# A change to a kernel

A Trainium2 kernel in Tile for eight cores. Each change is traced through the code before it is run; then its result is given, and at the end why.

## The inputs

From the reference program:

~~~python
D_MODEL = 2048
BATCH = 1
SEQ = 256
DEPTH = 1
CHUNK = 64
LEFT_CHUNKS = 8
BAND = (LEFT_CHUNKS + 1) * CHUNK
MEM_LEN = 256
A_HEADS = 16
A_HEAD_DIM = 64
A_WIDTH = A_HEADS * A_HEAD_DIM
MAX_REL = 128
B_HEADS = 16
QK_NOPE = 128
QK_ROPE = 64
V_HEAD = 128
Q_LORA = 512
KV_LORA = 512
ROPE_THETA = 10000.0
B_WIDTH = B_HEADS * V_HEAD
Q_BLOCK = 128
X_HEADS = 4
X_HEAD_DIM = D_MODEL // X_HEADS
D_FF = 5504
N_BRANCH = 2
IN_SPLITS = (A_WIDTH, 2 * A_WIDTH, 3 * A_WIDTH, 3 * A_WIDTH + Q_LORA,
             3 * A_WIDTH + Q_LORA + KV_LORA + QK_ROPE)
IN_COLS = 3 * A_WIDTH + Q_LORA + KV_LORA + QK_ROPE + N_BRANCH * D_MODEL
ALPHA = (2.0 * DEPTH) ** 0.25
BETA = (8.0 * DEPTH) ** -0.25
LN_EPS = 1e-5
RMS_EPS = 1e-6
NEG_INF = -1e30
kernel_name = 'hybrid_chunked_mla_macaron_deepnorm'
~~~

The reference program's inputs, by name, type and shape, before any split over the cores:

~~~text
x: bfloat16 [1, 256, 2048]
mem: bfloat16 [1, 256, 2048]
ffn1_w_in: bfloat16 [1, 2048, 11008]
ffn1_w_out: bfloat16 [1, 5504, 2048]
ln_ffn1_g: bfloat16 [1, 2048]
ln_ffn1_b: bfloat16 [1, 2048]
w_in: bfloat16 [1, 2048, 8256]
gate_bias: bfloat16 [1, 4096]
rel_bias: bfloat16 [1, 16, 257]
q_a_norm: bfloat16 [1, 512]
w_q_b: bfloat16 [1, 512, 3072]
kv_a_norm: bfloat16 [1, 512]
w_kv_b: bfloat16 [1, 512, 4096]
w_o_a: bfloat16 [1, 1024, 2048]
w_o_b: bfloat16 [1, 2048, 2048]
w_out: bfloat16 [1, 2048, 2048]
ln_mix_g: bfloat16 [1, 2048]
ln_mix_b: bfloat16 [1, 2048]
mem_ln_g: bfloat16 [1, 2048]
mem_ln_b: bfloat16 [1, 2048]
w_xq: bfloat16 [1, 2048, 2048]
w_xkv: bfloat16 [1, 2048, 4096]
w_xo: bfloat16 [1, 2048, 2048]
ln_x_g: bfloat16 [1, 2048]
ln_x_b: bfloat16 [1, 2048]
ffn2_w_in: bfloat16 [1, 2048, 11008]
ffn2_w_out: bfloat16 [1, 5504, 2048]
ln_ffn2_g: bfloat16 [1, 2048]
ln_ffn2_b: bfloat16 [1, 2048]
~~~

## The kernel

This version passes the check below. Parts that the changes do not touch are left out, as marked.

~~~python
import numpy as np
import concourse.bass as bass
from concourse import mybir
BF = mybir.dt.bfloat16
F32 = mybir.dt.float32
F16 = mybir.dt.float16
I32 = mybir.dt.int32
ACT = mybir.ActivationFunctionType
ALU = mybir.AluOpType
AX = mybir.AxisListType
GROUPS = [list(range(8))]
ALL = ("core_a", "core_b", "hbm")
PAIRS = ("core_a", "core_b")
ALPHA = float(2.0 ** 0.25)
NEG = -1e30
D = 2048
def input_shard_spec():
    return {
        "ffn1_w_out": (None, ALL, None),
        "ffn2_w_out": (None, ALL, None),
        "rel_bias": (None, ALL, None),
        "w_q_b": (None, None, ALL),
# ... lines 23 to 30 left out
def _tables():
    inv = 1.0 / (10000.0 ** (np.arange(0, 64, 2, dtype=np.float32) / 64))
    ang = np.arange(256, dtype=np.float32)[:, None] * inv[None, :]
    cos, sin = np.cos(ang), np.sin(ang)
    rope = np.concatenate([cos, cos, -sin, sin], axis=1).astype(np.float32)
    p = np.arange(128)
    ident = np.eye(128, dtype=np.float32)
    flip = ident[::-1].copy()
    blk = (p[:, None] % 16 == p[None, :] % 16).astype(np.float32) / D
    return rope, np.concatenate([ident, flip, blk], axis=1)
def kernel(tc, ins, outs):
    nc = tc.nc
    out = outs[0]
    pe, act, dve, pool_e, sp = nc.tensor, nc.scalar, nc.vector, nc.gpsimd, nc.sync
    pid = sp.partition_id()
    rope_np, const_np = _tables()
    rope_d = nc.inline_tensor(rope_np, name="rope_tab")
    const_d = nc.inline_tensor(const_np, name="const_tab")
    window = []
    done = {}
    now = [0.0]
    dclk = [1.0]
    def arrive(key):
        done[key] = dclk[0] + 2.0
    def ld(dst, src):
        inst = sp.dma_start(out=dst, in_=src)
        w = 6 if len(window) < 24 else 2
        if len(window) >= w:
            tc.add_manual_dep(
                inst.ins,
                window[-w].ins.name,
                mybir.DependencyInfo(mybir.DependencyClass.Sync, mybir.DependencyReason.DATA),
                reason="load window",
            )
        window.append(inst)
        run_bytes = 2 * dst.shape[-1]
        slow = 1.0 if run_bytes >= 512 else 1.34 if run_bytes >= 256 else 1.8
        dclk[0] = max(dclk[0], now[0]) + float(np.prod(dst.shape)) * 2 / 330e3 * slow
        return inst
    with (
        tc.sbuf_pool(name="big", bufs=1) as wp,
        tc.sbuf_pool(name="rx", bufs=1) as rx,
        tc.sbuf_pool(name="cst", bufs=1) as cp,
        tc.sbuf_pool(name="tmp", bufs=2) as tp,
        tc.sbuf_pool(name="tmp1", bufs=1) as t1p,
        tc.psum_pool(name="acc", bufs=6) as pacc,
        tc.psum_pool(name="tps", bufs=2) as ptp,
        tc.tile_pool(name="dr", bufs=1, space=bass.MemoryType.DRAM) as drp,
    ):
        rs_rx = [rx.tile([128, 8, 258], F16, name=f"rs_rx{h}") for h in range(2)]
        h_all = [rx.tile([128, 8, 16, 16], F16, name=f"h_all{h}") for h in range(2)]
        lat_all = rs_rx
        o_all = [rx.tile([128, 8, 384], F16, name=f"o_all{h}") for h in range(2)]
        m_all = rx.tile([128, 8, 512], F16, name="m_all")
        f_rx = [m_all[:, :, bass.ts(h, 256)] for h in range(2)]
        h_lo = [o_all[h][:, :, 0:256] for h in range(2)]
        shared = [t[:] for t in (*rs_rx, *h_all, *o_all, m_all)]
        const_f = cp.tile([128, 384], F32, name="const_f")
        act.dma_start(out=const_f[:], in_=const_d[:, :])
        ident = cp.tile([128, 128], BF, name="ident")
        flip = cp.tile([128, 128], BF, name="flip")
        dve.tensor_copy(ident[:], const_f[:, 0:128])
        identh = cp.tile([128, 128], F16, name="identh")
# ... lines 94 to 97 left out
        xh = wp.tile([128, 2, D], BF, name="xh", tag="s8a")
        w1 = ins["ffn1_w_in"][0].rearrange("(k p) n -> p k n", p=128)
        w2 = ins["ffn2_w_in"][0].rearrange("(k p) n -> p k n", p=128)
        def ffn_in_tile(name, c, w, step=4):
            t = wp.tile([128, 4, 1392], BF, name=f"{name}{c}", tag=f"fi{c}")
            for kk in range(0, 4, step):
                ts = slice(kk, kk + step)
                ks = slice(4 * c + kk, 4 * c + kk + step)
                ld(t[:, ts, 0:704], w[:, ks, bass.ds(pid * 688, 704)])
                ld(t[:, ts, 704:752], w[:, ks, bass.ds(pid * 688 + 6144, 48)])
                ld(t[:, ts, 752:1392], w[:, ks, bass.ds(pid * 688 + 5504, 640)])
            return t
        def small(dst, src):
            dclk[0] += 0.25
            sp.dma_start(out=dst, in_=src)
        own_x = cp.tile([128, 2, 256], BF, name="own_x")
        own_m = cp.tile([128, 2, 256], BF, name="own_m")
        ln_gb = {}
        def load_gb(nm):
            t = cp.tile([128, 2, 256], BF, name=f"gb_{nm}")
            for i, c in enumerate(("g", "b")):
                v = ins[f"{nm}_{c}"][0]
                small(t[:, i, :], bass.AP(v.tensor, v.offset, [[256, 8], [0, 16], [1, 256]]))
            ln_gb[nm] = t
            pool_e.tensor_scalar(t[:, 0, :], t[:, 0, :], 0.0625, None, ALU.mult)
        gain_d = drp.tile([1024], BF, name="gain_d")
        lgb = cp.tile([128, 1], BF, name="lgb")
        lg = cp.tile([128, 1], F32, name="lg")
        gbias = cp.tile([128, 4], BF, name="gbias")
        gbh = cp.tile([128, 4], F32, name="gbh")
        ext = drp.tile([2, 384], BF, name="ext")
        rel = ins["rel_bias"][0]
        rel_s = cp.tile([2, 384], BF, name="rel_s")
        rel_f = cp.tile([2, 1], F32, name="rel_f")
        hank = cp.tile([128, 2, 2, 128], BF, name="hank")
        rope_t = cp.tile([128, 2, 128], F32, name="rope_t")
        def small0():
            for g in range(2):
                small(own_m[:, g, :], ins["mem"][0][bass.ts(g, 16), :].rearrange("t (c f) -> c t f", c=8))
            load_gb("mem_ln")
            arrive("small")
        def small1():
            small(rel_s[:, 0:257], rel[:, :])
            small(gain_d[0:512], ins["q_a_norm"][0])
            small(gain_d[512:1024], ins["kv_a_norm"][0])
            for i in range(2):
                small(
                    gbias[:, 2 * i : 2 * i + 2],
                    ins["gate_bias"][0][bass.ds(pid * 256 + 2048 * i, 256)].rearrange("(m p) -> p m", p=128),
                )
        def small2():
            for h in range(2):
                small(
                    own_x[:, h, :],
                    x[bass.ds(pid * 16 + 128 * h, 16), :].rearrange("t (c f) -> c t f", c=8),
                )
            small(lgb[:], gain_d[bass.ds(pid * 128, 128)].rearrange("(p o) -> p o", o=1))
            load_gb("ln_ffn1")
            dve.tensor_copy(lg[:], lgb[:])
            dve.tensor_scalar(gbh[:], gbias[:], 0.5, None, ALU.mult)
            dve.tensor_copy(rel_f[:], rel_s[:, 256:257])
            dve.tensor_scalar(rel_s[:, 257:384], rel_s[:, 129:256], 0.0, rel_f[:, 0:1], ALU.mult, ALU.add)
        def small3():
            small(ext[:], rel_s[:])
            load_gb("ln_mix")
        def small4():
            small(rope_t[:], rope_d[:, :].rearrange("(h p) f -> p h f", p=128))
            load_gb("ln_x")
            for hd in range(2):
                for far in range(2):
                    e = ext[hd : hd + 1, 0:128]
                    small(hank[:, hd, far, :], bass.AP(e.tensor, e.offset + 1 + 128 * far, [[1, 128], [1, 128]]))
            load_gb("ln_ffn2")
        w1i = []
        for c in range(4):
            for h in range(2):
                ld(xh[:, h, bass.ts(c, 512)], x[bass.ts(h, 128), bass.ts(c, 512)])
            w1i.append(ffn_in_tile("f1i", c, w1, 4 if c else 2))
            arrive(f"w1i{c}")
            (small0, small1, small2, small3)[c]()
        def up_slice(m):
            return slice(752 + 128 * m, 880 + 128 * m)
        fo_rem = cp.tile([128, D], BF, name="fo_rem")
        pool_e.memset(fo_rem[:], 0.0)
        def ffn_out_tiles(name):
            w = ins[name][0]
            tiles = []
            for k in range(5):
                t = wp.tile([128, D], BF, name=f"{name}{k}", tag=f"fo{k}")
                ld(t[:], w[bass.ts(k, 128), :])
                tiles.append(t)
            ld(fo_rem[0:48, :], w[640:688, :])
            return tiles + [fo_rem]
        w1o = ffn_out_tiles("ffn1_w_out")
        arrive("w1o")
        small4()
        xkv = ins["w_xkv"][0].rearrange("(k p) n -> p k n", p=128)
        wk = wp.tile([128, 16, 512], BF, name="wk", tag="s16")
        for q in range(4):
            ld(wk[:, bass.ts(q, 4), :], xkv[:, bass.ts(q, 4), bass.ds((pid // 2) * 512, 512)])
        arrive("wk")
        maskh = cp.tile([128, 128], BF, name="maskh")
        pool_e.memset(maskh[:], 0.0)
        pool_e.memset(maskh[0:64, 0:64], NEG)
        ones = cp.tile([128, 1], F32, name="ones")
        pool_e.memset(ones[:], 1.0)
        kaz, qaT, vaz, kpz, zg = [], [], [], [], []
        for h in range(2):
            t = cp.tile([128, 2, 128], F16, name=f"kaz{h}")
            pool_e.memset(t[:], 0.0)
            kaz.append(t)
            t = cp.tile([128, 2, 128], F16, name=f"vaz{h}")
            pool_e.memset(t[:], 0.0)
            vaz.append(t)
            qaT.append(cp.tile([128, 128], F16, name=f"qaT{h}"))
            kpz.append(cp.tile([128, 2, 128], F16, name=f"kpz{h}"))
            zg.append(cp.tile([128, 4, 128], F16, name=f"zg{h}"))
        def newton_rsqrt16(v, n, tag):
            y = tp.tile([128, n], F32, name="nw_y", tag=f"nw_y{tag}")
            dve.tensor_scalar(y[:].bitcast(I32), v.bitcast(I32), -0.5, 1597463007.0, ALU.mult, ALU.add)
            for off in (-3.0, -12.0):
                a = tp.tile([128, n], F32, name="nw_a", tag=f"nw_a{tag}")
                if n == 1:
                    dve.scalar_tensor_tensor(a[:], y[:], v, y[:], ALU.mult, ALU.mult)
                else:
                    dve.tensor_tensor(a[:], y[:], y[:], ALU.mult)
                    dve.tensor_tensor(a[:], a[:], v, ALU.mult)
                y2 = tp.tile([128, n], F32, name="nw_y", tag=f"nw_y{tag}")
# ... lines 226 to 228 left out
        def ln_core(tag, t, st, gb, dst, lo=None):
            junk = t1p.tile([128, 256], BF, name="ln_junk")
            act.activation(junk[:], t, ACT.Square, accum_out=st[:, 1:2])
            yield 0, 2.4, 0
            ps = ptp.tile([128, 2], F32, name="ln_ps", tag="tp")
            pe.matmul(ps[:], blk, st[:], start=True, stop=True)
            mv = t1p.tile([128, 2], F32, name="ln_mv", tag=f"ln_mv{tag}")
            dve.tensor_copy(mv[:], ps[:])
            nv = t1p.tile([128, 1], F32, name="ln_nv", tag=f"ln_nv{tag}")
            dve.scalar_tensor_tensor(nv[:], mv[:, 0:1], mv[:, 0:1], mv[:, 1:2], ALU.mult, ALU.subtract)
            v = t1p.tile([128, 1], F32, name="ln_v", tag=f"ln_v{tag}")
            dve.tensor_scalar(v[:], nv[:], -1.0, 1e-5, ALU.mult, ALU.add)
            u = t1p.tile([128, 256], F32, name="ln_u", tag=f"ln_u{tag}")
            dve.scalar_tensor_tensor(u[:], t, mv[:, 0:1], gb[:, 0, :], ALU.subtract, ALU.mult)
            yield 0.1, 1.2, 0
            y = newton_rsqrt16(v[:], 1, tag)
            yield 0, 0.9, 0
            if lo is None:
                dve.scalar_tensor_tensor(dst, u[:], y[:], gb[:, 1, :], ALU.mult, ALU.add)
            else:
                dve.scalar_tensor_tensor(u[:], u[:], y[:], gb[:, 1, :], ALU.mult, ALU.add)
                dve.tensor_copy(dst, u[:])
                dve.tensor_tensor(lo, u[:], dst, ALU.subtract)
            yield 0, 0.6 if lo is None else 1.2, 0
            return u
        def transpose_rows(dst, src):
            ps = ptp.tile([128, 2, 128], F16, name="tr_ps", tag="tp")
            for s in range(2):
                pe.transpose(ps[:, s, :], src[:, bass.ts(s, 128)], identh[:])
            for s in range(2):
                dve.tensor_copy(
                    dst.rearrange("f t (c s) -> f s c t", s=2)[:, s],
                    ps[:, s, :].rearrange("f (c t) -> f c t", t=16),
                )
# ... lines 263 to 266 left out
        ):
            sems = list(cc.sems)
            def gather(dst, src, pat="R p f -> S p R f"):
                sem = sems.pop()
                inc = cc.remote_dma_broadcast_einops(dst, src, remote_sem=sem, repeat=pat)
                cc.wait_inc(sem, inc, acquire=[dst])
                return sent(np.prod(src.shape) / 32768)
            def scatter(dst, src):
                sem = sems.pop()
                inc = cc.remote_dma_broadcast_einops(
                    dst, src, remote_sem=sem,
                    rearrange="R (S p) (c f) -> S (c p) R f", sizes=dict(p=16, c=8),
                )
                cc.wait_inc(sem, inc, acquire=[dst])
                return sent(1.0)
            def sent(size):
                wait = min(max(dclk[0] - now[0], 0.0), 3.0)
                dclk[0] = max(dclk[0], now[0]) + 1.46 * size
                return 1.2 + wait + 1.46 * size
            tasks = []
            def spawn(gen, rank=1):
                tasks.append([rank, now[0], gen, None])
            def run():
                while tasks:
                    live = []
                    for i, (rank, ready, _, need) in enumerate(tasks):
                        if need is not None:
                            if need not in done:
                                continue
                            ready = max(ready, done[need])
                        live.append((max(ready, now[0]), rank, i))
                    assert live, [t[3] for t in tasks]
                    when, _, i = min(live)
                    now[0] = when
                    task = tasks[i]
                    try:
# ... lines 303 to 306 left out
                    if isinstance(got, str):
                        task[3] = got
                    else:
                        now[0] += got[0]
                        task[0], task[1], task[3] = got[2], now[0] + got[1], None
            def hlo(hf, k):
                return h_lo[hf].rearrange("p r (t k) -> p r t k", k=16)[:, :, :, k]
            def hk(hf, k):
                return h_all[hf][:].rearrange("p r t k -> p (r t) k")[:, :, k]
            KO = (5, 0, 1, 2, 3, 4)
            resid = [cp.tile([128, 256], F32, name=f"resid{h}") for h in range(2)]
            def swiglu(dst, g_ps, u_ps, rows, n):
                th = tp.tile([128, n], F16, name="sw_th", tag="sw_th")
                act.activation(th[0:rows, :], g_ps, ACT.Tanh, scale=0.5)
                s = tp.tile([128, n], F32, name="sw_s", tag="sw_s")
                dve.scalar_tensor_tensor(s[0:rows, :], th[0:rows, :], 1.0, g_ps, ALU.add, ALU.mult)
                dve.tensor_tensor(dst, s[0:rows, :], u_ps, ALU.mult)
            aT = cp.tile([128, 6, 256], F16, name="aT")
            pool_e.memset(aT[:, 5, :], 0.0)
            def row_out(hf, lhs, wts, rank):
                part = tp.tile([128, D], F16, name="part")
                n = len(lhs)
                for c in range(4):
                    ps = pacc.tile([128, 512], F32, name="ro_ps", tag="acc")
                    for k in range(n):
                        pe.matmul(ps[:], lhs[k], wts[k][:, bass.ts(c, 512)], start=(k == 0), stop=(k == n - 1))
                    act.copy(part[:, bass.ts(c, 512)], ps[:])
                    yield n * 0.263, 0, rank
                yield 0, scatter(rs_rx[hf][:, :, 0:256], part[:]), 0
            def ln_stage(hf, scale, gb, last=False, split=False):
                rs = rs_rx[hf][:, :, 0:256]
                s1 = t1p.tile([128, 4, 256], F16, name="s1")
                dve.tensor_tensor(s1[:], rs[:, 0:4, :], rs[:, 4:8, :], ALU.add)
                s2 = t1p.tile([128, 2, 256], F16, name="s2")
                dve.tensor_tensor(s2[:], s1[:, 0:2, :], s1[:, 2:4, :], ALU.add)
                s3 = t1p.tile([128, 256], F16, name="s3")
                dve.tensor_tensor(s3[:], s2[:, 0, :], s2[:, 1, :], ALU.add)
                t = t1p.tile([128, 256], F32, name="ln_t", tag=f"ln_t{hf}")
                st = tp.tile([128, 2], F32, name="ln_st")
                dve.scalar_tensor_tensor(t[:], s3[:], scale, resid[hf][:], ALU.mult, ALU.add, accum_out=st[:, 0:1])
                hb = t1p.tile([128, 256], BF if last else F16, name="ln_hb", tag=f"ln_hb{hf}")
                lo = tp.tile([128, 256], F16, name="ln_lo") if split else None
                xn = yield from ln_core(hf, t[:], st, gb, hb[:], lo[:] if split else None)
                if last:
                    gather(f_rx[hf], hb[:].bitcast(F16))
                    return
                hT = tp.tile([128, 16, 16], F16, name="ln_hT")
                transpose_rows(hT[:], hb[:])
                lat = gather(h_all[hf][:].rearrange("p r t k -> p r (t k)"), hT[:].rearrange("p t k -> p (t k)"))
                r = resid[hf]
                if split:
                    lT = tp.tile([128, 16, 16], F16, name="ln_lT")
                    transpose_rows(lT[:], lo[:])
                    gather(h_lo[hf], lT[:].rearrange("p t k -> p (t k)"))
                    act.activation(r[:], xn[:], ACT.Copy, scale=ALPHA)
                else:
                    act.activation(r[:], hb[:], ACT.Copy, scale=ALPHA)
                yield 0.2, lat + 0.2, 1 + hf
            mT = cp.tile([128, 2, 16, 16], F16, name="mT")
            kxT = cp.tile([128, 4, 256], F16, name="kxT")
            vx = cp.tile([128, 2, 256], F16, name="vx")
            m_v = m_all[:].rearrange("p r (t k) -> p (r t) k", k=16)
            def mem_norm():
                yield "small"
                for g in range(2):
                    t = t1p.tile([128, 256], F32, name="ln_t", tag="ln_t0")
                    st = tp.tile([128, 2], F32, name="ln_st")
                    act.activation(t[:], own_m[:, g, :], ACT.Copy, accum_out=st[:, 0:1])
                    hb = t1p.tile([128, 256], F16, name="ln_hb", tag="ln_hb0")
                    yield from ln_core(0, t[:], st, ln_gb["mem_ln"], hb[:])
                    transpose_rows(mT[:, g], hb[:])
                lat = gather(m_all[:], mT[:].rearrange("p g t k -> p (g t k)"))
                for h in range(2):
                    act.activation(resid[h][:], own_x[:, h, :], ACT.Copy, scale=ALPHA)
                yield 0, lat, 3.5
                done["mem"] = now[0]
            def mem_kv():
                yield "mem"
                yield "wk"
                for m in range(4):
                    ps = pacc.tile([128, 256], F32, name="kx_ps", tag="acc")
                    for k in range(16):
                        pe.matmul(ps[:], wk[:, k, bass.ts(m, 128)], m_v[:, :, k], start=(k == 0), stop=(k == 15))
                        if k % 4 == 3:
                            yield 0.53, 0, 1.5
                    act.copy(kxT[:, m, :], ps[:])
                done["kx"] = now[0]
                yield "wv"
                for g in range(2):
                    ps = pacc.tile([128, 256], F32, name="vx_ps", tag="acc")
                    for k in range(16):
                        pe.matmul(ps[:], m_v[:, bass.ts(g, 128), k], W["wv"][:, k, :], start=(k == 0), stop=(k == 15))
                        if k % 4 == 3:
                            yield 0.53, 0, 1.5
                    act.copy(vx[:, g, :], ps[:])
                done["vx"] = now[0]
            xT = wp.tile([128, 16, 256], BF, name="xT", tag="s8b")
            wi = ins["w_in"][0].rearrange("(k p) n -> p k n", p=128)
            W = {}
            def ffn1():
                accs = [pacc.tile([128, 2, 256], F32, name=f"f1_{m}", tag="acc") for m in range(6)]
                def turn(c):
                    ps = ptp.tile([128, 4, 256], BF, name="xt_ps", tag="tp")
                    for kk in range(4):
                        for h in range(2):
                            pe.transpose(ps[:, kk, bass.ts(h, 128)], xh[:, h, bass.ts(4 * c + kk, 128)], ident[:])
                    act.copy(xT[:, 4 * c : 4 * c + 2, :], ps[:, 0:2])
                    dve.tensor_copy(xT[:, 4 * c + 2 : 4 * c + 4, :], ps[:, 2:4])
                turn(0)
                for c in range(4):
                    w = w1i[c]
                    yield f"w1i{c}"
                    def mm(kk, m):
                        k = 4 * c + kk
                        st, sp_ = (k == 0), (k == 15)
                        if m < 5:
                            pe.matmul(accs[m][:, 0, :], w[:, kk, bass.ts(m, 128)], xT[:, k, :], start=st, stop=sp_, skip_group_check=True)
                            pe.matmul(accs[m][:, 1, :], w[:, kk, up_slice(m)], xT[:, k, :], start=False, stop=sp_, skip_group_check=True)
                        else:
                            pe.matmul(accs[m][0:112, 0, :], w[:, kk, 640:752], xT[:, k, :], start=st, stop=sp_)
                    if c < 3:
                        for kk in range(4):
# ... lines 429 to 431 left out
                            if kk == 2:
                                turn(c + 1)
                        if c == 2:
                            load_wv()
                            load_vlk()
                            load_qk()
                    else:
                        for m in (5, 0, 1, 2, 3, 4):
                            for kk in range(4):
                                mm(kk, m)
                            if m < 5:
                                swiglu(aT[:, m, :], accs[m][:, 0, :], accs[m][:, 1, :], 128, 256)
                            else:
                                swiglu(aT[0:48, 5, :], accs[5][0:48, 0, :], accs[5][64:112, 0, :], 48, 256)
                            yield 1.05, 0, 1
                done["f1in"] = now[0]
                load_gate(0)
                load_gate(1)
                spawn(half(0), 1)
                spawn(half(1), 2)
            def load_wv():
                W["wv"] = wv = wp.tile([128, 16, 256], BF, name="wv", tag="s8a")
                for q in range(2):
                    ld(wv[:, bass.ts(q, 8), :], xkv[:, bass.ts(q, 8), bass.ds(pid * 256 + 2048, 256)])
                arrive("wv")
            def load_vlk():
                W["vlk"] = w_vlk = wp.tile([128, 16, 320], BF, name="w_vlk", tag="fi0")
                for q in range(2):
                    ks = bass.ts(q, 8)
                    ld(w_vlk[:, ks, 0:128], wi[:, ks, bass.ds(pid * 128 + 3072, 128)])
                arrive("lat")
                for q in range(2):
                    ks = bass.ts(q, 8)
                    ld(w_vlk[:, ks, 128:192], wi[:, ks, 4096:4160])
                    ld(w_vlk[:, ks, 192:320], wi[:, ks, bass.ds(pid * 128 + 2048, 128)])
                arrive("vlk")
            def load_qk():
                W["qk"] = w_qk = wp.tile([128, 16, 256], BF, name="w_qk", tag="fi1")
                for i in range(2):
                    for q in range(2):
                        ks = bass.ts(q, 8)
                        ld(w_qk[:, ks, bass.ts(i, 128)], wi[:, ks, bass.ds(pid * 128 + 1024 * i, 128)])
                arrive("qk")
            def load_gate(i):
                t = wp.tile([128, 16, 256], BF, name=f"wg{i}", tag=f"fi{2 + i}")
                for q in range(2):
                    ks = bass.ts(q, 8)
                    ld(t[:, ks, :], wi[:, ks, bass.ds(pid * 256 + 4160 + 2048 * i, 256)])
                W.setdefault("wg", []).append(t)
                arrive(f"wg{i}")
            def load_rest():
                yield "row1_1"
                W["wkvb"] = wkvb = wp.tile([128, 4, 512], BF, name="wkvb", tag="fo1")
                ld(wkvb[:], ins["w_kv_b"][0].rearrange("(k p) n -> p k n", p=128))
                W["wqb"] = wqb = wp.tile([128, 4, 384], BF, name="wqb", tag="fo2")
                ld(wqb[:], ins["w_q_b"][0].rearrange("(k p) n -> p k n", p=128))
                arrive("wb")
                W["woa"] = woa = wp.tile([128, 8, 256], BF, name="woa", tag="fo0")
                ld(woa[:], ins["w_o_a"][0].rearrange("(k p) n -> p k n", p=128))
                W["wob"] = []
                for q in range(2):
                    t = wp.tile([128, 8, 256], BF, name=f"wob{q}", tag=f"fo{3 + q}")
                    W["wob"].append(t)
                    ld(t[:], ins["w_o_b"][0].rearrange("(k p) n -> p k n", p=128)[:, bass.ts(q, 8), :])
                W["wout"] = wout = wp.tile([128, 2, D], BF, name="wout", tag="s8b")
                for q in range(2):
                    ld(wout[:, q, :], ins["w_out"][0].rearrange("(k p) n -> p k n", p=128)[:, q, :])
                arrive("wo")
                yield "kx"
                W["wxq"] = wxq = wp.tile([128, 16, 512], BF, name="wxq", tag="s16")
                for q in range(4):
                    ld(wxq[:, bass.ts(q, 4), :], ins["w_xq"][0].rearrange("(k p) n -> p k n", p=128)[:, bass.ts(q, 4), :])
                arrive("wxq")
                yield "vx"
                W["wxo"] = wxo = wp.tile([128, 2, D], BF, name="wxo", tag="s8a")
                for q in range(2):
                    ld(wxo[:, q, :], ins["w_xo"][0].rearrange("(k p) n -> p k n", p=128)[:, q, :])
                arrive("wxo")
                W["w2i"] = []
                for c, key in enumerate(("vlk1", "qk1", "g1", "g1")):
                    yield key
                    W["w2i"].append(ffn_in_tile("f2i", c, w2))
                    arrive(f"w2i{c}")
                yield "y1"
                W["w2o"] = ffn_out_tiles("ffn2_w_out")
                arrive("w2o")
            def rope(dst, src, hf, heads):
                tab = rope_t[:, hf, :]
                t1 = t1p.tile([128, heads, 64], F32, name="rp1")
                t2 = t1p.tile([128, heads, 64], F32, name="rp2")
                for i in range(heads):
                    s = src[:, bass.ts(i, 64)]
                    dve.tensor_tensor(t1[:, i, :], s, tab[:, 0:64], ALU.mult)
                    dve.tensor_tensor(t2[:, i, 0:32], s[:, 32:64], tab[:, 64:96], ALU.mult)
                    dve.tensor_tensor(t2[:, i, 32:64], s[:, 0:32], tab[:, 96:128], ALU.mult)
                dve.tensor_tensor(dst, t1[:].rearrange("p a b -> p (a b)"), t2[:].rearrange("p a b -> p (a b)"), ALU.add)
            def mixer_proj(hf):
                yield "lat"
                w_vlk = W["vlk"]
                lps = pacc.tile([128, 128], F32, name="lat_ps", tag="acc")
                for k in range(16):
                    pe.matmul(lps[:], w_vlk[:, k, 0:128], hk(hf, k), start=(k == 0), stop=False)
                yield 1.06, 0.4, 1 + 0.1 * hf
                for k in range(16):
                    pe.matmul(lps[:], w_vlk[:, k, 0:128], hlo(hf, k), start=False, stop=(k == 15))
                yield 1.06, 0, 1 + 0.1 * hf
                lat = tp.tile([128, 258], F16, name="lat")
                sq = t1p.tile([128, 128], F32, name="sq")
                act.activation(sq[:], lps[:], ACT.Square)
                dve.tensor_scalar(lat[:, 0:128], lps[:], lg[:], None, ALU.mult)
                dve.scalar_tensor_tensor(lat[:, 128:256], lps[:], lg[:], lat[:, 0:128], ALU.mult, ALU.subtract)
                spawn(proj_rest(hf), 1 + 0.1 * hf)
                yield 0, 0.6, 0
                sps = ptp.tile([128, 1], F32, name="ss_ps", tag="tp")
                pe.matmul(sps[:], sq[:], ones[:], start=True, stop=True)
                dve.tensor_copy(lat[:, 256:257].bitcast(BF), sps[:])
                dve.tensor_tensor(lat[:, 257:258].bitcast(BF), sps[:], lat[:, 256:257].bitcast(BF), ALU.subtract)
                yield 0.3, gather(lat_all[hf][:], lat[:]), 0
            def proj_rest(hf):
# ... lines 551 to 553 left out
                ps = pacc.tile([128, 2, 128], F32, name="qk_ps", tag="acc")
# ... lines 555 to 562 left out
                ps = pacc.tile([128, 192], F32, name="vlk_ps", tag="acc")
# ... lines 564 to 571 left out
                kp = tp.tile([128, 3, 64], F16, name="kp")
# ... lines 573 to 578 left out
                kps = ptp.tile([128, 2, 128], F16, name="kp_ps", tag="tp")
# ... lines 580 to 584 left out
            def gates(hf):
                yield "wg0"
                yield "wg1"
                ps = pacc.tile([128, 4, 128], F32, name="g_ps", tag="acc")
# ... lines 589 to 597 left out
            oT = [tp.tile([128, 3, 128], F16, name="oT") for _ in range(2)]
            knT, vB = [None, None], [None, None]
            def softmax(s_ps, n, scale, tag):
                mx = t1p.tile([128, 1], F32, name="sm_mx", tag=f"sm_mx{tag}")
                dve.tensor_reduce(mx[:], s_ps, AX.X, ALU.max, negate=True)
                if scale is not None:
                    m2 = t1p.tile([128, 1], F32, name="sm_m2", tag=f"sm_m2{tag}")
                    dve.tensor_tensor(m2[:], mx[:], scale, ALU.mult)
                    mx = m2
                p = t1p.tile([128, n], F16, name="sm_p", tag=f"smp{tag}")
                sm = t1p.tile([128, 1], F32, name="sm_s", tag=f"sm_s{tag}")
                act.activation(p[:], s_ps, ACT.Exp, bias=mx[:], scale=1.0 if scale is None else scale, accum_out=sm[:])
                yield 0, 1.1, 0
                rs = t1p.tile([128, 1], F32, name="sm_r", tag=f"sm_r{tag}")
# ... lines 612 to 615 left out
            def transpose_p(p, nb, tag):
                pT = t1p.tile([128, nb, 128], F16, name="pT", tag=f"pT{tag}")
                ps = ptp.tile([128, nb, 128], F16, name="pT_ps", tag="tp")
                for b in range(nb):
                    pe.transpose(ps[:, b, :], p[:, bass.ts(b, 128)], identh[:])
                dve.tensor_copy(pT[:], ps[:])
                yield 0.07 * nb, 0.5, 0
                return pT
            def a_head(hf, i, res):
                nb = hf + 1
                ps = pacc.tile([128, 128 * nb], F32, name="sa_ps", tag="acc")
# ... lines 627 to 636 left out
            def att_a(hf):
# ... lines 638 to 646 left out
                ps = pacc.tile([128, 128], F32, name="oa_ps", tag="acc")
# ... lines 648 to 653 left out
            def mla_proj(hf):
# ... lines 655 to 657 left out
                v = t1p.tile([128, 2], F32, name="rms_v", tag=f"rms_v{hf}")
# ... lines 659 to 663 left out
                qs = t1p.tile([128, 1], F32, name="rms_qs", tag=f"rms_qs{hf}")
                dve.tensor_scalar(qs[:], y[:, 0:1], float(192 ** -0.5), None, ALU.mult)
                ps = pacc.tile([128, 512], F32, name="kv_ps", tag="acc")
# ... lines 667 to 673 left out
                kn = tp.tile([128, 2, 2, 128], F16, name="kn", tag="kq")
                dve.tensor_scalar(kn[:, 0], psv[:, :, 0, :], y[:, 1:2], None, ALU.mult)
                dve.scalar_tensor_tensor(kn[:, 1], psv[:, :, 0, :], y[:, 1:2], kn[:, 0], ALU.mult, ALU.subtract)
                vb = cp.tile([128, 2, 128], F16, name=f"vb{hf}")
                act.activation(vb[:], psv[:, :, 1, :], ACT.Copy, scale=y[:, 1:2])
                vB[hf] = vb
                qps = pacc.tile([128, 2, 128], F32, name="qn_ps", tag="acc")
# ... lines 681 to 687 left out
                pps = pacc.tile([128, 2, 64], F32, name="qp_ps", tag="acc")
# ... lines 689 to 695 left out
                qn = tp.tile([128, 2, 2, 128], F16, name="qn", tag="kq")
                act.copy(qn[:, 0], qps[:])
                kps = ptp.tile([128, 2, 2, 128], F16, name="kn_ps", tag="tp")
# ... lines 699 to 701 left out
                kt = cp.tile([128, 2, 2, 128], F16, name=f"knT{hf}")
                act.copy(kt[:], kps[:])
                knT[hf] = kt
                qp = tp.tile([128, 128], F16, name="qp")
# ... lines 706 to 708 left out
                qps2 = ptp.tile([128, 128], F16, name="qpT_ps", tag="tp")
                pe.transpose(qps2[:], qp[:], identh[:])
                qpT = tp.tile([128, 128], F16, name="qpT")
# ... lines 712 to 715 left out
            def b_head(hf, i, qs, qn, qpT):
                nb = hf + 1
                ps = pacc.tile([128, 128 * nb], F32, name="sb_ps", tag="acc")
# ... lines 719 to 728 left out
                ops = pacc.tile([128, 128], F32, name="ob_ps", tag="acc")
# ... lines 730 to 734 left out
            def mixer_out(hf):
                yield "wo"
                woa, wob, wout = W["woa"], W["wob"], W["wout"]
                zT = tp.tile([128, 2, 128], F16, name="zT")
                za = t1p.tile([128, 2, 128], F32, name="za")
                for m in range(2):
                    ps = pacc.tile([128, 2, 128], F32, name="y_ps", tag="acc")
# ... lines 742 to 758 left out
            def cross(hf):
                wxq, wxo = W["wxq"], W["wxo"]
                ps = pacc.tile([128, 4, 128], F32, name="xq_ps", tag="acc")
                for m in range(4):
                    for k in range(16):
                        pe.matmul(ps[:, m], wxq[:, k, bass.ts(m, 128)], hk(hf, k), start=(k == 0), stop=(k == 15))
                    yield 1.06, 0, 2 + 0.1 * hf
                qx = tp.tile([128, 4, 128], F16, name="qx", tag="kq")
                act.activation(qx[:, 0:2], ps[:, 0:2], ACT.Copy, scale=xscale)
                dve.tensor_scalar(qx[:, 2:4], ps[:, 2:4], xscale, None, ALU.mult)
                yield 0, 0.5, 0
                ps = pacc.tile([128, 256], F32, name="sx_ps", tag="acc")
                for m in range(4):
                    pe.matmul(ps[:], qx[:, m, :], kxT[:, m, :], start=(m == 0), stop=(m == 3))
                yield 0.53, 0.1, 0
                p = yield from softmax(ps[:], 256, None, f"x{hf}")
                pT = yield from transpose_p(p, 2, f"x{hf}")
                ops = pacc.tile([128, 2, 128], F32, name="ox_ps", tag="acc")
                for m in range(2):
                    for b in range(2):
                        pe.matmul(ops[:, m, :], vx[:, b, bass.ts(m, 128)], pT[:, b, :], start=(b == 0), stop=(b == 1))
                ox = tp.tile([128, 2, 128], F16, name="ox")
                act.copy(ox[:, 0], ops[:, 0])
                dve.tensor_copy(ox[:, 1], ops[:, 1])
                yield 0.27, 0.4, 0
                yield from row_out(hf, [ox[:, k, :] for k in range(2)], [wxo[:, k, :] for k in range(2)], 2 + 0.1 * hf)
            def ffn2(hf):
                hs = bass.ts(hf, 128)
                yield "w2i3"
                w2i = W["w2i"]
                for m in (5, 0, 1, 2, 3, 4):
                    ps = pacc.tile([128, 2, 128], F32, name="f2_ps", tag="acc")
                    for k in range(16):
                        w, kk = w2i[k // 4], k % 4
                        st, sp_ = (k == 0), (k == 15)
                        if m < 5:
                            pe.matmul(ps[:, 0], w[:, kk, bass.ts(m, 128)], hk(hf, k), start=st, stop=sp_)
                        else:
                            pe.matmul(ps[0:112, 0], w[:, kk, 640:752], hk(hf, k), start=st, stop=sp_)
                    yield 1.06, 0, 3 + 0.1 * hf
                    if m < 5:
                        for k in range(16):
                            pe.matmul(ps[:, 1], w2i[k // 4][:, k % 4, up_slice(m)], hk(hf, k), start=(k == 0), stop=(k == 15))
                        yield 1.06, 0, 3 + 0.1 * hf
                        swiglu(aT[:, m, hs], ps[:, 0, :], ps[:, 1, :], 128, 128)
                    else:
                        swiglu(aT[0:48, 5, hs], ps[0:48, 0, :], ps[64:112, 0, :], 48, 128)
                yield 0, 0.9, 3 + 0.1 * hf
                yield "w2o"
                yield from row_out(hf, [aT[:, k, hs] for k in KO], [W["w2o"][k] for k in KO], 3 + 0.1 * hf)
            def half(hf):
                hs = bass.ts(hf, 128)
                yield "w1o"
                yield from row_out(hf, [aT[:, k, hs] for k in KO], [w1o[k] for k in KO], 1 + 0.1 * hf)
                done[f"row1_{hf}"] = now[0]
                yield from ln_stage(hf, 0.25, ln_gb["ln_ffn1"], split=True)
                yield from mixer_proj(hf)
                qs, qn, qpT = yield from mla_proj(hf)
                yield f"kp{hf}"
                if hf:
                    yield "bh00"
                    yield "bh01"
                for i in range(2):
                    spawn(b_head(hf, i, qs, qn, qpT), 0)
                yield f"oa{hf}"
                yield f"bh{hf}0"
                yield f"bh{hf}1"
                yield 0, gather(o_all[hf][:], oT[hf][:].rearrange("p a b -> p (a b)")), 1 + hf
                yield from mixer_out(hf)
                yield from ln_stage(hf, 0.5, ln_gb["ln_mix"])
                yield "wxq"
                yield "wxo"
                yield from cross(hf)
                yield from ln_stage(hf, 1.0, ln_gb["ln_x"])
                yield from ffn2(hf)
                yield from ln_stage(hf, 0.25, ln_gb["ln_ffn2"], last=True)
                for q in range(2):
                    eng = act if q and hf else sp
                    for c in range(4 * q, 4 * q + 4):
                        eng.dma_start(
                            out=out[0, hs, bass.ts(c, 256)].rearrange("(r p) f -> p r f", p=16).bitcast(F16),
                            in_=f_rx[hf][16 * c : 16 * c + 16, :, :],
                        )
# ... lines 842 to 847 left out
~~~

## The check

Each version is built for the chip and then run in the instruction-level simulator with its race detector on. The run must end, and the outputs must be finite and agree with the reference within bounds. A version can fail by a data race, a semaphore race, a deadlock, NaN or inf, wrong values, a read of memory that it has not written, or a refusal by the build. The simulator fills memory that was never written with NaN and refuses most reads of bytes that still belong to an earlier tile. Tile gives a tile its slot at its first write; tiles of one tag take their slots in the order in which the code first writes them, while other ready work may be reordered; a deadlock over slots is found when the kernel is built.

## Change 1, to the kernel above

~~~diff
--- before.py
+++ after.py
@@ -54,18 +54,22 @@
         done[key] = dclk[0] + 2.0
     def ld(dst, src):
         inst = sp.dma_start(out=dst, in_=src)
-        w = 6 if len(window) < 24 else 2
-        if len(window) >= w:
-            tc.add_manual_dep(
-                inst.ins,
-                window[-w].ins.name,
-                mybir.DependencyInfo(mybir.DependencyClass.Sync, mybir.DependencyReason.DATA),
-                reason="load window",
-            )
-        window.append(inst)
+        size = float(np.prod(dst.shape)) * 2
+        limit, total = (3.2e6 if len(window) < 24 else 1.15e6), size
+        for earlier, amount in reversed(window):
+            total += amount
+            if total > limit:
+                tc.add_manual_dep(
+                    inst.ins,
+                    earlier.ins.name,
+                    mybir.DependencyInfo(mybir.DependencyClass.Sync, mybir.DependencyReason.DATA),
+                    reason="load window",
+                )
+                break
+        window.append((inst, size))
         run_bytes = 2 * dst.shape[-1]
-        slow = 1.0 if run_bytes >= 512 else 1.34 if run_bytes >= 256 else 1.8
-        dclk[0] = max(dclk[0], now[0]) + float(np.prod(dst.shape)) * 2 / 330e3 * slow
+        slow = 1.0 if run_bytes >= 512 else 1.83
+        dclk[0] = max(dclk[0], now[0]) + size / 330e3 * slow
         return inst
     with (
         tc.sbuf_pool(name="big", bufs=1) as wp,
@@ -182,20 +186,16 @@
         def ffn_out_tiles(name):
             w = ins[name][0]
             tiles = []
+            ld(fo_rem[0:48, :], w[640:688, :])
             for k in range(5):
                 t = wp.tile([128, D], BF, name=f"{name}{k}", tag=f"fo{k}")
                 ld(t[:], w[bass.ts(k, 128), :])
                 tiles.append(t)
-            ld(fo_rem[0:48, :], w[640:688, :])
             return tiles + [fo_rem]
         w1o = ffn_out_tiles("ffn1_w_out")
         arrive("w1o")
         small4()
         xkv = ins["w_xkv"][0].rearrange("(k p) n -> p k n", p=128)
-        wk = wp.tile([128, 16, 512], BF, name="wk", tag="s16")
-        for q in range(4):
-            ld(wk[:, bass.ts(q, 4), :], xkv[:, bass.ts(q, 4), bass.ds((pid // 2) * 512, 512)])
-        arrive("wk")
         maskh = cp.tile([128, 128], BF, name="maskh")
         pool_e.memset(maskh[:], 0.0)
         pool_e.memset(maskh[0:64, 0:64], NEG)
@@ -314,6 +314,7 @@
             def hk(hf, k):
                 return h_all[hf][:].rearrange("p r t k -> p (r t) k")[:, :, k]
             KO = (5, 0, 1, 2, 3, 4)
+            KF = (*range(8, 16), *range(8))
             resid = [cp.tile([128, 256], F32, name=f"resid{h}") for h in range(2)]
             def swiglu(dst, g_ps, u_ps, rows, n):
                 th = tp.tile([128, n], F16, name="sw_th", tag="sw_th")
@@ -333,6 +334,20 @@
                     act.copy(part[:, bass.ts(c, 512)], ps[:])
                     yield n * 0.263, 0, rank
                 yield 0, scatter(rs_rx[hf][:, :, 0:256], part[:]), 0
+            def row_out_early(hf, lhs, wts):
+                part = tp.tile([128, D], F16, name="part")
+                pss = [pacc.tile([128, 512], F32, name="ro_ps", tag="acc") for _ in range(4)]
+                n = len(lhs)
+                for k in range(n):
+                    for c in range(4):
+                        pe.matmul(pss[c][:], lhs[k], wts[k][:, bass.ts(c, 512)], start=(k == 0), stop=(k == n - 1))
+                    yield 1.05, 0, 0.9
+                for c in range(4):
+                    if c % 2:
+                        dve.tensor_copy(part[:, bass.ts(c, 512)], pss[c][:])
+                    else:
+                        act.copy(part[:, bass.ts(c, 512)], pss[c][:])
+                yield 0, scatter(rs_rx[hf][:, :, 0:256], part[:]) + 0.6, 0
             def ln_stage(hf, scale, gb, last=False, split=False):
                 rs = rs_rx[hf][:, :, 0:256]
                 s1 = t1p.tile([128, 4, 256], F16, name="s1")
@@ -375,6 +390,7 @@
                     hb = t1p.tile([128, 256], F16, name="ln_hb", tag="ln_hb0")
                     yield from ln_core(0, t[:], st, ln_gb["mem_ln"], hb[:])
                     transpose_rows(mT[:, g], hb[:])
+                yield "row1_1"
                 lat = gather(m_all[:], mT[:].rearrange("p g t k -> p (g t k)"))
                 for h in range(2):
                     act.activation(resid[h][:], own_x[:, h, :], ACT.Copy, scale=ALPHA)
@@ -382,15 +398,6 @@
                 done["mem"] = now[0]
             def mem_kv():
                 yield "mem"
-                yield "wk"
-                for m in range(4):
-                    ps = pacc.tile([128, 256], F32, name="kx_ps", tag="acc")
-                    for k in range(16):
-                        pe.matmul(ps[:], wk[:, k, bass.ts(m, 128)], m_v[:, :, k], start=(k == 0), stop=(k == 15))
-                        if k % 4 == 3:
-                            yield 0.53, 0, 1.5
-                    act.copy(kxT[:, m, :], ps[:])
-                done["kx"] = now[0]
                 yield "wv"
                 for g in range(2):
                     ps = pacc.tile([128, 256], F32, name="vx_ps", tag="acc")
@@ -400,6 +407,15 @@
                             yield 0.53, 0, 1.5
                     act.copy(vx[:, g, :], ps[:])
                 done["vx"] = now[0]
+                yield "wk"
+                for m in range(4):
+                    ps = pacc.tile([128, 256], F32, name="kx_ps", tag="acc")
+                    for k in range(16):
+                        pe.matmul(ps[:], W["wk"][k // 8][:, k % 8, bass.ts(m, 128)], m_v[:, :, k], start=(k == 0), stop=(k == 15))
+                        if k % 4 == 3:
+                            yield 0.53, 0, 1.5
+                    act.copy(kxT[:, m, :], ps[:])
+                done["kx"] = now[0]
             xT = wp.tile([128, 16, 256], BF, name="xT", tag="s8b")
             wi = ins["w_in"][0].rearrange("(k p) n -> p k n", p=128)
             W = {}
@@ -432,7 +448,6 @@
                             if kk == 2:
                                 turn(c + 1)
                         if c == 2:
-                            load_wv()
                             load_vlk()
                             load_qk()
                     else:
@@ -445,8 +460,6 @@
                                 swiglu(aT[0:48, 5, :], accs[5][0:48, 0, :], accs[5][64:112, 0, :], 48, 256)
                             yield 1.05, 0, 1
                 done["f1in"] = now[0]
-                load_gate(0)
-                load_gate(1)
                 spawn(half(0), 1)
                 spawn(half(1), 2)
             def load_wv():
@@ -486,6 +499,8 @@
                 W["wqb"] = wqb = wp.tile([128, 4, 384], BF, name="wqb", tag="fo2")
                 ld(wqb[:], ins["w_q_b"][0].rearrange("(k p) n -> p k n", p=128))
                 arrive("wb")
+                load_gate(0)
+                load_gate(1)
                 W["woa"] = woa = wp.tile([128, 8, 256], BF, name="woa", tag="fo0")
                 ld(woa[:], ins["w_o_a"][0].rearrange("(k p) n -> p k n", p=128))
                 W["wob"] = []
@@ -493,11 +508,20 @@
                     t = wp.tile([128, 8, 256], BF, name=f"wob{q}", tag=f"fo{3 + q}")
                     W["wob"].append(t)
                     ld(t[:], ins["w_o_b"][0].rearrange("(k p) n -> p k n", p=128)[:, bass.ts(q, 8), :])
+                load_wv()
                 W["wout"] = wout = wp.tile([128, 2, D], BF, name="wout", tag="s8b")
                 for q in range(2):
                     ld(wout[:, q, :], ins["w_out"][0].rearrange("(k p) n -> p k n", p=128)[:, q, :])
                 arrive("wo")
-                yield "kx"
+                W["wk"] = []
+                for h, key in enumerate(("vlk1", "qk1")):
+                    yield key
+                    t = wp.tile([128, 8, 512], BF, name=f"wk{h}", tag=f"fi{h}")
+                    for q in range(2):
+                        ks = slice(8 * h + 4 * q, 8 * h + 4 * q + 4)
+                        ld(t[:, bass.ts(q, 4), :], xkv[:, ks, bass.ds((pid // 2) * 512, 512)])
+                    W["wk"].append(t)
+                arrive("wk")
                 W["wxq"] = wxq = wp.tile([128, 16, 512], BF, name="wxq", tag="s16")
                 for q in range(4):
                     ld(wxq[:, bass.ts(q, 4), :], ins["w_xq"][0].rearrange("(k p) n -> p k n", p=128)[:, bass.ts(q, 4), :])
@@ -507,10 +531,10 @@
                 for q in range(2):
                     ld(wxo[:, q, :], ins["w_xo"][0].rearrange("(k p) n -> p k n", p=128)[:, q, :])
                 arrive("wxo")
-                W["w2i"] = []
-                for c, key in enumerate(("vlk1", "qk1", "g1", "g1")):
+                W["w2i"] = [None] * 4
+                for c, key in ((2, "g1"), (3, "g1"), (0, "kx"), (1, "kx")):
                     yield key
-                    W["w2i"].append(ffn_in_tile("f2i", c, w2))
+                    W["w2i"][c] = ffn_in_tile("f2i", c, w2, 2)
                     arrive(f"w2i{c}")
                 yield "y1"
                 W["w2o"] = ffn_out_tiles("ffn2_w_out")
@@ -784,21 +808,21 @@
                 yield from row_out(hf, [ox[:, k, :] for k in range(2)], [wxo[:, k, :] for k in range(2)], 2 + 0.1 * hf)
             def ffn2(hf):
                 hs = bass.ts(hf, 128)
-                yield "w2i3"
+                yield "w2i1"
                 w2i = W["w2i"]
                 for m in (5, 0, 1, 2, 3, 4):
                     ps = pacc.tile([128, 2, 128], F32, name="f2_ps", tag="acc")
-                    for k in range(16):
+                    for k in KF:
                         w, kk = w2i[k // 4], k % 4
-                        st, sp_ = (k == 0), (k == 15)
+                        st, sp_ = (k == KF[0]), (k == KF[-1])
                         if m < 5:
                             pe.matmul(ps[:, 0], w[:, kk, bass.ts(m, 128)], hk(hf, k), start=st, stop=sp_)
                         else:
                             pe.matmul(ps[0:112, 0], w[:, kk, 640:752], hk(hf, k), start=st, stop=sp_)
                     yield 1.06, 0, 3 + 0.1 * hf
                     if m < 5:
-                        for k in range(16):
-                            pe.matmul(ps[:, 1], w2i[k // 4][:, k % 4, up_slice(m)], hk(hf, k), start=(k == 0), stop=(k == 15))
+                        for k in KF:
+                            pe.matmul(ps[:, 1], w2i[k // 4][:, k % 4, up_slice(m)], hk(hf, k), start=(k == KF[0]), stop=(k == KF[-1]))
                         yield 1.06, 0, 3 + 0.1 * hf
                         swiglu(aT[:, m, hs], ps[:, 0, :], ps[:, 1, :], 128, 128)
                     else:
@@ -808,8 +832,10 @@
                 yield from row_out(hf, [aT[:, k, hs] for k in KO], [W["w2o"][k] for k in KO], 3 + 0.1 * hf)
             def half(hf):
                 hs = bass.ts(hf, 128)
-                yield "w1o"
-                yield from row_out(hf, [aT[:, k, hs] for k in KO], [w1o[k] for k in KO], 1 + 0.1 * hf)
+                if hf == 0:
+                    yield from row_out_early(hf, [aT[:, k, hs] for k in KO], [w1o[k] for k in KO])
+                else:
+                    yield from row_out(hf, [aT[:, k, hs] for k in KO], [w1o[k] for k in KO], 1.1)
                 done[f"row1_{hf}"] = now[0]
                 yield from ln_stage(hf, 0.25, ln_gb["ln_ffn1"], split=True)
                 yield from mixer_proj(hf)
@@ -828,6 +854,7 @@
                 yield from ln_stage(hf, 0.5, ln_gb["ln_mix"])
                 yield "wxq"
                 yield "wxo"
+                yield "kx"
                 yield from cross(hf)
                 yield from ln_stage(hf, 1.0, ln_gb["ln_x"])
                 yield from ffn2(hf)
~~~

### Trace

1. The hunks, in diff order.
 - `ld`: the load window is counted in bytes (3.2e6, later 1.15e6), not in loads; `window` now holds pairs.
 - `ffn_out_tiles`: the `fo_rem[0:48, :]` load moves ahead of the five `fo{k}` loads.
 - The early `wk` load (tag `s16`) goes.
 - `KF` is a new k order, 8..15 then 0..7.
 - `row_out_early`: new, four `acc` PSUM tiles at once, one `part`, copies on ScalarE and VectorE, one scatter into `rs_rx[hf]`.
 - `mem_norm`: a `yield "row1_1"` enters ahead of the `m_all` gather and the two `resid` writes.
 - `mem_kv`: V now precedes K, and K reads `W["wk"][k // 8][:, k % 8, ...]`.
 - `ffn1`: `load_wv`, `load_gate(0)` and `load_gate(1)` leave; all three enter `load_rest`.
 - `load_rest`: `wk0`/`wk1` in tags `fi0`/`fi1`; `w2i` filled in order 2, 3, 0, 1 with step 2.
 - `ffn2`: waits on `w2i1`, uses `KF`. `half`: drops `yield "w1o"`, half 0 takes `row_out_early`; a `yield "kx"` precedes `cross`.

2. Load window. Does each dependency point backward? The loop walks `reversed(window)` before the new pair is appended, so the edge always goes to an older load. The first `ffn_in_tile` load with step 2 is 128·2·704·2 = 360448 bytes; several fit 3.2e6 before an edge appears. The largest `ld` shown, `wkvb`, is 524288 bytes and fits 1.15e6 twice. No name `w` of the old code is used after it. Closed by the backward walk.

3. `fo_rem`. Its rows 48..127 come from `pool_e.memset(fo_rem[:], 0.0)`, which precedes the first call of `ffn_out_tiles`. For the second call the load must follow half 0's and half 1's first row outputs; Tile tracks that write-after-read on the same tile. The values are unchanged.

4. `row_out_early` in PSUM. Four [128, 512] fp32 tiles take a 2 KiB bank each; `acc` has six slots. The six `f1_` tiles are consumed by `swiglu` before `half` runs, so slots come free in turn. Each of the four groups owns a bank: for k = 0 `start` is set, k = 1..4 neither, k = 5 `stop`. The Trainium skill says a first matmul clears the bits of its own bank only, so the interleaved groups do not disturb each other. VectorE and ScalarE copy out of different banks. Closed.

5. `KF` in `ffn2`. First k is 8 (`start`), a middle one is 15 and then 0, last is 7 (`stop`). Index `w2i[k // 4]`: 8 gives 2, 0 gives 0. `W["w2i"]` has four entries, filled before `arrive("w2i1")`, which is the last of the four. `w2i` is read after `yield "w2i1"`. Closed.

6. Tags. `fi0`: `f1i0`, `w_vlk`, `wk0`, `f2i0`; `fi1`: `f1i1`, `w_qk`, `wk1`, `f2i1`; `fi2`/`fi3`: `f1i`, `wg`, `f2i`. `s8a`: `xh`, `wv`, `wxo`; `s16`: only `wxq`. `wk0` [8, 512] bf16 is 8192 bytes in a slot of 4·1392·2 = 11136. Chunk halves: h = 1, q = 1 loads k 12..15 to tile rows 4..7, and k = 15 reads `W["wk"][1][:, 7]`. It matches. `wk0` awaits key `vlk1`, `f2i0` awaits `kx`; the setters of `vlk1`, `qk1` and `g1` stand in the left-out parts of `proj_rest` and `gates`.

7. Event cycles in the task model. `kx` needs `wk`, which needs `vlk1` and `qk1`; `vx` needs `mem` and `wv`; `mem` needs `row1_1`, which needs only half 1's row output. `load_rest` also starts at `row1_1`. `cross` needs `kx`, `wxq`, `wxo`. No printed edge returns to an earlier key, so no cycle appears here.

8. `mem_norm` and `resid`. After the change the lines run `yield "row1_1"`, then `lat = gather(m_all[:], ...)`, then `act.activation(resid[h][:], own_x[:, h, :], ACT.Copy, scale=ALPHA)`. The first reader is `ln_stage(0)`: `dve.scalar_tensor_tensor(t[:], s3[:], scale, resid[hf][:], ...)`. The question is which is traced first. Both are plain Python generators, so the order in which `run` resumes them is program order.
 Let both halves be spawned at time T. `half(0)` has rank 1 and `half(1)` rank 2, so half 0 goes first; each of its six steps adds 1.05 and returns rank 0.9, ahead of half 1's 2. At T + 6.3 it emits the copies and scatter and yields `0, scatter + 0.6, 0`. `sent(1.0)` is 1.2 + wait + 1.46 with wait in 0..3, so half 0 is ready between T + 9.56 and T + 12.56.
 Half 1 then starts no earlier than T + 6.3, with four steps of 6·0.263 = 1.578, reaching T + 12.61 before its scatter, and sleeps at least 2.66 more: ready no earlier than T + 15.27. Only on that resume does `done["row1_1"]` get set.
 `min(live)` picks the smaller time, and half 0 has the smaller ready time; if other work pushes `now` past both, both have rank 0 and the smaller index wins, which is half 0, spawned first.

9. On its resume half 0 sets `done["row1_0"]` and enters `ln_stage(0)`. There is no yield between its start and the read of `resid[0]`. So that read is traced while `mem_norm` is still parked on `row1_1`.
 Does another line write `resid[0]` sooner? The printed writers are `mem_norm` and the tail of `ln_stage` itself (`r = resid[hf]`), which comes after the read. The tile is created in `cp` with no memset. Before the change `mem_norm` awaited only `small`, which let the write come early; the new yield takes that away. The scheduler cannot repair it: tracked dependencies follow traced order, so the later write would be a write-after-read. The left-out lines of `run` and after `half` handle tasks and spawning as far as the print shows, and no first write is seen there.

10. Half 1: `row1_1` is set and `ln_stage(1)` starts on the same resume, with no yield, so `resid[1]` too is read before `mem_norm` can resume. The fault is doubled.

11. Weighing. The remaining hunks close in steps 2 to 6. The read of `resid` ahead of any write is fixed by the traced order and does not depend on timing on the chip. It is met in the first layer norm, before anything numerical could spread to an output. The forecast is a failure as a read of memory never written.

Verdict before the run: it reads memory that it has not written, or goes out of bounds (chance of passing: 4 in 100).

### Result

The version read memory that it had not written, or went out of bounds.

~~~text
concourse.bass_interp.WorkerFailure: Worker process crashed during simulation: 1 (exit code 1), 2 (exit code 1), 3 (exit code 1), 5 (exit code 1), 6 (exit code 1), 7 (exit code 1), 8 (exit code 1)
Worker 1 raised RuntimeError: Attempt to read data for sbuf tensor resid0_251 (id: 55) accessed memory that's uninitialized
(The other workers' errors are in this exception's `raised`, and on stderr.)
~~~

## Trying a fix

Steps 8 to 10 found this fault: `resid0_251` is `resid[0]`, read by `ln_stage(0)` while `mem_norm` is parked on the added `yield "row1_1"`. Both `resid` writes need only `own_x`; moving them above that yield keeps the delayed gather and covers `resid[1]` too.

~~~diff
--- before.py
+++ after.py
@@ -391,8 +391,8 @@
                     yield from ln_core(0, t[:], st, ln_gb["mem_ln"], hb[:])
                     transpose_rows(mT[:, g], hb[:])
+                for h in range(2):
+                    act.activation(resid[h][:], own_x[:, h, :], ACT.Copy, scale=ALPHA)
                 yield "row1_1"
                 lat = gather(m_all[:], mT[:].rearrange("p g t k -> p (g t k)"))
-                for h in range(2):
-                    act.activation(resid[h][:], own_x[:, h, :], ACT.Copy, scale=ALPHA)
                 yield 0, lat, 3.5
                 done["mem"] = now[0]
~~~

`mem_norm` waits for `small` and two short layer norms, so both writes should be traced during `ffn1`, before either `ln_stage`. `own_x` is loaded by `small2`, traced earlier. No tile, byte of space or semaphore is added. The remaining risk is a second fault in the moved loads, the four open `acc` tiles or the later use of `m_all`, which the first read hid; the printed keys and tags show none. Chance of passing: 80 in 100.

The patched version passed the check.

The passing run confirms that with both `resid` writes traced before `yield "row1_1"` this kernel builds and agrees with the reference; it was not run on a chip. The patch cures the fault, and the gather stays delayed. That the writes fall during `ffn1` rests on left-out spawn lines. They could also stand directly after `resid` is created, since `small2` has already loaded `own_x`.

## Why change 1 failed

The rule, no read before the first write, comes from the check's text. Tile orders accesses as they are traced, so a write traced late cannot serve an earlier read. Before the change `mem_norm` awaited only `small` ahead of these copies, likely leaving them time during `ffn1`. On a chip the sum would take leftover SBUF bytes, so it would be harmed (not run).

The trace in hindsight. The forecast was right. Steps 8 to 10 decided it. The result confirms half 0's read; the second fault, half 1's in step 10, is not named by the message, and the patched version has neither.

Step 2 is false at "The largest `ld` shown, `wkvb`, is 524288 bytes": `ffn_in_tile` with step 4 loads 128·4·704·2 = 720896. The dependency still points backward.

Step 7 is incomplete on `kx`: it waits for `mem`, as before, and, since `mem_kv` now does V first, also for `wv`.

Step 8 rested partly on left-out lines of `run`; step 6 left the setters of `vlk1`, `qk1` and `g1` open. The patched version settles the doubts about slots and cycles.

To carry over. When a wait is inserted into a generator that traces kernel code, list every write behind it and check that no reader that needs such a write is traced before the generator has resumed and traced it, including readers that run on the very resume that sets the awaited key.
